# A change to a kernel

A Trainium2 kernel in raw Bass. Each change is traced through the code before it is run; then its result is given, and at the end why.

## The inputs

From the reference program:

~~~python
D_MODEL = 1024
BATCH = 1
SEQ = 256
DEPTH = 2
N_MIXERS = 2
CONV_WIDTH = 3
HEAD_DIM = 64
N_Q_HEADS = D_MODEL // HEAD_DIM
N_KV_HEADS = 4
GROUP = N_Q_HEADS // N_KV_HEADS
WINDOW = 128
BLOCK = 128
D_FF = ((8 * D_MODEL // 3 + 255) // 256) * 256
QKV_WIDTH = (N_Q_HEADS + 2 * N_KV_HEADS) * HEAD_DIM
N_CONV_LAYERS = (DEPTH + 1) // 2
N_ATTN_LAYERS = DEPTH // 2
EPS = 1e-6
DEPTH_2 = 1
N_HEADS = 8
HEAD_DIM_2 = D_MODEL // N_HEADS
ATTN_WIDTH = N_HEADS * HEAD_DIM_2
ROT_DIM = HEAD_DIM_2 // 4
ROPE_THETA = 500000.0
MOBA_BLOCK = 256
MOBA_TOPK = 3
Q_CHUNK = 32
LRU_WIDTH = D_MODEL
LRU_BLOCKS = 4
LRU_BLOCK_WIDTH = LRU_WIDTH // LRU_BLOCKS
CONV_WIDTH_2 = 4
LRU_C = 8.0
D_FF_2 = 4 * D_MODEL
NORM_EPS = 1e-6
MASK_VALUE = -1e30
SPLITS = (ATTN_WIDTH, 2 * ATTN_WIDTH, 3 * ATTN_WIDTH,
          3 * ATTN_WIDTH + LRU_WIDTH, 3 * ATTN_WIDTH + 2 * LRU_WIDTH,
          3 * ATTN_WIDTH + 2 * LRU_WIDTH + D_MODEL)
IN_COLS = 3 * ATTN_WIDTH + 2 * LRU_WIDTH + 2 * D_MODEL
def setup_inputs(seed=0):
    out = dict(first_inputs(seed))
    for name, value in second_inputs(seed + 1).items():
        if name != "x":
            out[name + "_2"] = value
    return out
def setup_inputs(seed=0):
    import zlib
    import numpy as np
    out = dict(_drawn_inputs(seed))
    spreads = {}
    factors = {'attn_q_gain': 5.0,
     'attn_k_gain': 4.958,
     'attn_sinks': 27.234,
     'conv_b_2': 3.382,
     'b_rg_a_2': 58.897,
     'b_rg_i_2': 33.669,
     'mlp_post_norm_2': 2.728}
    for name, (base, spread) in spreads.items():
        noise = np.random.default_rng([zlib.crc32(name.encode()), seed]).standard_normal(out[name].shape)
        drawn = base * np.exp(spread * noise) if base else spread * noise
        out[name] = jnp.asarray(drawn.astype(out[name].dtype))
    for name, factor in factors.items():
        out[name] = (out[name] * factor).astype(out[name].dtype)
    return out
~~~

## The kernel

This version passes the check below. Parts that the changes do not touch are left out, as marked.

~~~python
from contextlib import ExitStack
import concourse.bass as bass
from concourse import mybir
import numpy as np
F32 = mybir.dt.float32
F32R = mybir.dt.float32r
ACT = mybir.ActivationFunctionType
ALU = mybir.AluOpType
AX = mybir.AxisListType
P = 128
TOK = 256
D = 1024
KT = D // P
WARMING = 9
EPS = 1e-6
FF = 2816
FT = FF // P
HEADS1, KV1, HD1 = 16, 4, 64
HEADS2, HD2 = 8, 128
FF2 = 4096
ROT = 32
ROWS = 48
PIECE = 8 * P
# ... lines 24 to 31 left out
B0, T0 = {}, {}
_b = _t = 0
for _name, _n in BODIES:
    B0[_name], T0[_name] = _b, _t
# ... lines 36 to 56 left out
def vec_columns():
    at, out = 0, {}
# ... lines 59 to 67 left out
PAIRS1 = HEADS1 // 2
def head1(i):
    tile, half = divmod(i, 2)
    return 4 * (2 * (tile // 4) + half) + tile % 4
def build(nc, bias_in_dram, x_in, stream, vecs_in, sinks_in, cons_in, out):
    with ExitStack() as ctx:
        sb = lambda n, s, d=F32: ctx.enter_context(nc.sbuf_tensor(n, s, d))
# ... lines 75 to 79 left out
        xa = sb("xa", [P, KT, 2, TOK], F32R)
        xb = sb("xb", [P, KT, 2, TOK], F32R)
        spill = sb("spill", [P, 4, TOK])
# ... lines 83 to 85 left out
        sq = sb("sq", [P, 2, TOK])
        ssum = sb("ssum", [P, TOK])
        lnms = sb("lnms", [P, TOK])
        rbc = sb("rbc", [P, TOK])
# ... lines 90 to 93 left out
        kgain = sb("kgain", [P, 1])
# ... lines 95 to 104 left out
        den = sb("den", [P, 2, 4])
        esink = sb("esink", [P, 2, 4])
        rden = sb("rden", [P, 2, 4])
# ... lines 108 to 116 left out
        sb1 = lambda n, s: region1.enter_context(nc.sbuf_tensor(n, s, F32))
        qkv = sb1("qkv", [P, 12, TOK])
        lnk = sb1("lnk", [P, 2, TOK])
        kinv = sb1("kinv", [P, 2, TOK])
        vtok = sb1("vtok", [P, 2, TOK])
        sc1 = sb1("sc1", [P, 2, 2, 3 * P])
        pr1 = sb1("pr1", [P, 2, 2, 3 * P])
        pt1 = sb1("pt1", [P, 2, 3 * P])
        lnq = sb1("lnq", [P, 32])
        rq = sb1("rq", [P, 32])
        sb1("unused1", [P, 22 * 2 * TOK - (12 + 2 + 2 + 2) * TOK - 2 * 2 * 2 * 384 - 2 * 384 - 64])
        bias = sb1("bias", [P, HEADS1, 3 * P])
# ... lines 129 to 141 left out
        sc2 = sb2("sc2", [P, 2, 3 * P])
        pr2 = sb2("pr2", [P, 2, 3 * P])
        pt2 = sb2("pt2", [P, 2, 3 * P])
        region2.close()
        mix = q2
        bank = [ctx.enter_context(nc.psum_tensor(f"bank{i}", [P, 512], F32)) for i in range(8)]
        STAT, ATT, OUT = 4, 5, 7
        con = lambda name, n, rows=P: cons[0:rows, CON[name]:CON[name] + n]
        vec = lambda name, i: vecs[:, VEC[name] + i:VEC[name] + i + 1]
        small_in = sem("small_in")
        vecs_loaded = sem("vecs_loaded")
        x_loaded = [sem("x_loaded0"), sem("x_loaded1")]
        first_raw = [sem("first_raw0"), sem("first_raw1")]
        raw_loaded = [sem("raw_loaded0"), sem("raw_loaded1")]
        hi_ready = sem("hi_ready")
        lo_ready = sem("lo_ready")
        piece_done = sem("piece_done")
        spilled = sem("spilled")
# ... lines 160 to 163 left out
        emptied = sem("emptied")
# ... lines 165 to 169 left out
        sq_added = sem("sq_added")
# ... lines 171 to 181 left out
        kgain_ready = sem("kgain_ready")
        nsinks_ready = sem("nsinks_ready")
        bias_in = sem("bias_in")
        head_sq = sem("head_sq")
        head_stat = sem("head_stat")
        head_ln = sem("head_ln")
        head_inv = sem("head_inv")
        k_ready = sem("k_ready")
        v_turned = sem("v_turned")
        v_ready = sem("v_ready")
        scores = sem("scores")
        masked = sem("masked")
# ... lines 194 to 196 left out
        exped = sem("exped")
        den_step = sem("den_step")
# ... lines 199 to 201 left out
        pt_ready = sem("pt_ready")
        att_out = sem("att_out")
        att_copied = sem("att_copied")
        att_hi = sem("att_hi")
        att_lo = sem("att_lo")
# ... lines 207 to 241 left out
        SPLIT = {"mix0": 0, "cy": 8, "ffn0": 16, "hid0": 24, "mix1": 46, "ffn1": 54, "hid1": 62, "pre2": 84,
                 "mpre": 92, "hid2": 100}
        SCALED = {"bx": 0, "up0": 16, "up1": 38}
        NORM = {"mix0": 0, "ffn0": 1, "mix1": 2, "ffn1": 3, "pre2": 4, "post2": 5, "mpre": 6, "mpost": 7}
        LATE = {NORM[name] for name in ("mix0", "post2", "mpre", "mpost")}
        SQ0 = [sum(6 if m in LATE else 7 for m in range(n)) for n in range(9)]
        R0 = 4 * B0["x2"]
        AT = {name: 4 * B0[name] - R0 for name in ("x2", "q2", "k2", "rg", "v2", "g2", "ga", "gl", "ba")}
        CONV_AT = AT["q2"] - 4
        HEAD_AT = AT["v2"] + 5
        DST = {"x2": xl, "q2": q2, "k2": k2, "g2": g2, "ga": ga, "gl": gl}
        def segment_of(r):
# ... lines 254 to 259 stand in the diff
            i, odd = divmod(r - HEAD_AT, 3)
            return i if not odd and 0 <= i < HEADS2 else None
        def repeat(eng, count, body):
            if count >= 3:
# ... lines 264 to 270 left out
        def _(sp):
            sp.dma_start(vecs[:], vecs_in).then_inc(vecs_loaded, 16)
            sp.dma_start(x[:, 0:4, :], x_in[:, 0:4, :]).then_inc(x_loaded[0], 16)
            for p in range(4):
                at = chunk_offset(p // 2)
                src = stream[at:at + 2 * P * PIECE].rearrange("(p n) -> p n", p=P)
                half = slice(p % 2 * PIECE, (p % 2 + 1) * PIECE)
# ... lines 278 to 281 left out
            def load(b, h, offset, size, waits):
                if waits:
                    if h == 1:
                        sp.wait_ge(lo_ready, 4 * b - 4)
# ... lines 286 to 289 left out
                src = stream[bass.ds(offset, P * size)].rearrange("(p n) -> p n", p=P)
# ... lines 291 to 318 left out
        def _(pe):
            def blocks(slot, X, tiles, dst, first, last, at=0):
                narrow = dst[:, 0:TOK]
                for i0 in range(0, len(tiles), 2):
                    pair = [(i, tiles[i]) for i in range(i0, min(i0 + 2, len(tiles)))]
                    for i, k in pair:
                        if dst.shape[1] == 2 * TOK:
                            pe.matmul(dst, whi[:, slot, at + i, :], X[:, k, :, :], start=first and i == 0, stop=False)
                        else:
                            pe.matmul(narrow, whi[:, slot, at + i, :], X[:, k, 0, :], start=first and i == 0,
                                      stop=False)
                            pe.matmul(narrow, whi[:, slot, at + i, :], X[:, k, 1, :], start=False, stop=False)
                    for i, k in pair:
# ... lines 332 to 339 stand in the diff
                pe.wait_ge(sq_added, SQ0[norm + 1])
                ins = pe.matmul(bank[STAT][:, 0:TOK], con("ones", P), ssum[:], start=True, stop=norm not in LATE)
                if norm in LATE:
                    pe.wait_ge(squared, 8 * norm + 8)
                    ins = pe.matmul(bank[STAT][:, 0:TOK], con("ones", P), sq[:, 1, :], start=False, stop=True)
                ins.then_inc(stat_ready, 1)
            def keep_warm(count):
                for _ in range(count):
                    pe.matmul(bank[ATT][:, 0:TOK], con("ones", P), cons[:, 0:TOK], start=True, stop=True)
            def first_body(name, X, norm, split, split_at, order):
                seen = 0
                for step in order:
                    if step == "norm":
                        if norm is not None:
                            stat(norm)
                        continue
                    a, b, p = step
                    n, tile = 4 * B0[name] + p, T0[name] + p
                    if a == 0:
                        pe.wait_ge(lo_ready, n + 1)
                        if tile >= 4:
                            pe.wait_ge(emptied, tile - 3)
                    for k in range(a, b):
                        if k >= seen:
                            pe.wait_ge(split, split_at + k + 1)
                            seen = k + 1
                        ins = blocks(p, X, [k], acc(p, name in S0), k == 0, k == KT - 1, at=k)
                    if b == KT:
                        ins.then_inc(piece_done, 1)
# ... lines 369 to 381 left out
            def gated_down(name, split_at):
                for q in range(24):
# ... lines 384 to 386 left out
                    pe.wait_ge(lo_ready, n + 1)
# ... lines 388 to 391 left out
                    if c != 1:
                        pe.wait_ge(emptied, tile - 3)
                    blocks(n % 4, hid, range(k0, k0 + kts), acc(tile, c < 2), c != 1, c >= 1)\
                        .then_inc(piece_done, 1)
            pe.wait_ge(warm_ready, 1)
            for i in range(WARMING):
                pe.matmul(bank[ATT][:, 0:TOK], pt1[:, 0, 0:P], pt1[:, 1, 0:TOK], start=True, stop=True)
            first_body("bx", xa, NORM["mix0"], split_lo, SPLIT["mix0"], AS_LOADED)
            rest("bx", xa)
            def c_tiles():
                for i in range(8):
                    pe.wait_ge(lo_ready, 4 * B0["c"] + i + 1)
                    pe.wait_ge(emptied, T0["c"] + i - 3)
                    blocks(i % 4, xa, range(8), acc(i), True, True).then_inc(piece_done, 1)
            c_tiles()
            first_body("o", xb, None, split_lo, SPLIT["cy"], STAIR)
            rest("o", xb)
# ... lines 409 to 451 stand in the diff
                pe.wait_ge(normed, i + 1)
                if i >= 1:
                    pe.wait_ge(pt_ready, i)
                for h in range(2):
                    for j in range(3):
                        ins = pe.transpose(bank[ATT + h][:, j * P:(j + 1) * P], pr1[:, i % 2, h, j * P:(j + 1) * P],
                                           con("ident", P))
                ins.then_inc(pt_turned, 1)
            def values1(i):
                pe.wait_ge(pt_ready, i + 1)
                if i >= 2:
                    pe.wait_ge(att_copied, i - 1)
                for h in range(2):
                    o = bank[STAT if i % 2 == 0 else OUT][64 * h:64 * h + 64, :]
                    g = 2 * (i // 4) + h
                    v = [vtok[:, tb, g * 64:g * 64 + 64] for tb in range(2)]
                    pt = pt1[:, h, :]
                    pe.matmul(o[:, 0:P], v[0], pt[:, 0:P], start=True, stop=True)
# ... lines 470 to 497 stand in the diff
            gated_down("dn1", SPLIT["hid1"])
            def turn_v(t):
                pe.wait_ge(emptied, T0["v2"] + t + 1)
                if t >= 1:
                    pe.wait_ge(v2_ready, t)
                for tb in range(2):
                    ins = pe.transpose(bank[STAT][:, tb * P:(tb + 1) * P], vfm[:, t % 2, tb * P:(tb + 1) * P],
                                       con("ident", P))
                ins.then_inc(v2_turned, 1)
            def scores2(i):
                h = PAIRS1 + i
                pe.wait_ge(roped, 8 + i + 1)
                if i >= 2:
                    pe.wait_ge(masked, h - 1)
# ... lines 512 to 517 left out
            def turn2(i):
                h = PAIRS1 + i
                pe.wait_ge(probs, i + 1)
                if i >= 1:
                    pe.wait_ge(pt_ready, h)
                else:
                    pe.wait_ge(v2_ready, 8)
                for j in range(3):
                    ins = pe.transpose(bank[STAT][:, j * P:(j + 1) * P], pr2[:, i % 2, j * P:(j + 1) * P],
# ... lines 527 to 549 left out
            for r in range(4, AT["ba"]):
                n = R0 + r
                pe.wait_ge(lo_ready, n + 1)
                if AT["rg"] <= r < AT["v2"]:
# ... lines 554 to 561 left out
                    for m in range(4):
                        t = 4 * (part % 2) + m
                        ins = blocks(r % 4, xb, [t // 2 * 2, t // 2 * 2 + 1], rg_acc(part, m), True, True, at=2 * m)
# ... lines 565 to 585 left out
            for q in range(32):
                g, c, m = q // 8, q // 2 % 4, q % 2
                n, tile = 4 * B0["mdn"] + q, T0["mdn"] + 4 * g + m + (2 if c == 3 else 0)
                pe.wait_ge(lo_ready, n + 1)
                if q in (0, 6):
                    pe.wait_ge(split_lo, SPLIT["hid2"] + (24 if q == 0 else 32))
                if c in (0, 3):
                    pe.wait_ge(emptied, tile - 3)
                blocks(n % 4, hid, range(8 * c, 8 * c + 8), acc(tile, c < 3), c in (0, 3), c >= 2)\
                    .then_inc(piece_done, 1)
            stat(NORM["mpost"])
        @block.scalar
        def _(act):
            def round_weights(b, p, kts=8, free=True):
                if free:
                    if p % 2 == 0:
                        act.wait_ge(raw_loaded[p // 2], 16 * b + 16)
                    act.wait_ge(piece_done, 4 * b + p - 3)
                slot = (b % 2) * 2 + p // 2
                src = raw[:, slot, (p % 2) * kts * P:(p % 2 + 1) * kts * P]
                act.activation(whi[:, p, 0:kts, :].rearrange("p k m -> p (k m)"), src, ACT.Copy)\
                   .then_inc(hi_ready, 1)
# ... lines 608 to 616 stand in the diff
                elif norm > 0 and t == 0:
                    act.wait_ge(sq_added, SQ0[norm])
                elif norm > 0:
                    act.wait_ge(stat_ready, norm)
                act.activation(sq[:, t % 2, :], src, ACT.Square).then_inc(squared, 1)
            def norm_tile(t, gain, norm):
                act.activation(xa[:, t, 0, :], x[:, t, :], ACT.Copy, scale=vec(gain, t)).then_inc(split_hi, 1)
                square(t, norm, x[:, t, :])
            LOGS = "natural_log_exp_and_others"
            def rms(norm):
                act.wait_ge(stat_ready, norm + 1)
                act.activation(lnms[:], bank[STAT][:, 0:TOK], ACT.Ln, scale=1.0 / D, bias=EPS).then_inc(ln_ready, 1)
                act.wait_ge(ln_ready, norm + 1)
                act.activation(rbc[:], lnms[:], ACT.Exp, scale=-0.5).then_inc(rbc_ready, 1)
            act.preload_act_table_set(LOGS)
            act.wait_ge(vecs_loaded, 16)
            def first_tiles(tiles):
                for t in tiles:
                    act.activation(xa[:, t, 0, :], x[:, t, :], ACT.Copy, scale=vec("mix0", t)).then_inc(split_hi, 1)
# ... lines 636 to 686 left out
            def gated_up(name, norm, layer):
                base = 22 * layer
                def body(i):
                    for p in range(4):
# ... lines 691 to 699 left out
                        else:
                            act.wait_ge(hval_ready, base + 2 * i + p - 1)
                            act.activation(hid[:, 2 * i + p - 2, 0, :], z[:, p, :], ACT.Copy).then_inc(split_hi, 1)
                body(0)
                repeat(act, 10, lambda i: body(i + 1))
            def gated_down(name, gain, norm):
                act.preload_act_table_set(LOGS)
                for q in range(24):
# ... lines 708 to 711 left out
                    next_weights(4 * B0[name] + q)
                    if name == "dn0":
                        decay_constant(q)
                    if c == 2:
                        act.wait_ge(emptied, T0[name] + 4 * g + 2 + m + 1)
                        norm_tile(t, gain, norm)
# ... lines 718 to 754 stand in the diff
                    act.wait_ge(pt_turned, i - 1)
                act.wait_ge(negmax, i + 1)
                for b in range(2):
                    cols = slice(0, P) if b == 0 else slice(P, 3 * P)
                    for h in range(2):
                        j = 2 * b + h
                        act.activation(pr1[:, s, h, cols], sc1[:, s, h, cols], ACT.Exp, bias=nmx[:, s, j:j + 1],
                                       accum_out=den[:, s, j:j + 1])
                act.activation(esink[:, s, :], mx[:, s, :], ACT.Exp).then_inc(exped, 1)
            def copy_turned1(i):
                act.wait_ge(pt_turned, i + 1)
                if i >= 1:
                    act.wait_ge(att_out, i)
# ... lines 768 to 787 stand in the diff
                if i >= 2:
                    act.wait_ge(pt_turned, h - 1)
                act.activation(pr[:, s, 0:P], sc[:, s, 0:P], ACT.Exp, bias=nmx[:, s, 0:1],
                               accum_out=den[:, s, 0:1])
                act.activation(pr[:, s, P:3 * P], sc[:, s, P:3 * P], ACT.Exp, bias=nmx[:, s, 1:2],
                               accum_out=den[:, s, 1:2]).then_inc(exped, 1)
            def copy_turned(i, pt):
                h = PAIRS1 + i
                act.wait_ge(pt_turned, h + 1)
                if i >= 2:
                    act.wait_ge(att_out, h - 1)
                act.activation(pt[:, i % 2, :], bank[STAT][:, 0:3 * P], ACT.Copy).then_inc(pt_ready, 1)
            residual_part("wo", "ffn1", NORM["ffn1"])
            gated_up("up1", NORM["ffn1"], 1)
            gated_down("dn1", "pre2", NORM["pre2"])
            def beside(r):
                if 0 <= r - CONV_AT < 16:
                    t = (r - CONV_AT) // 2
                    if r % 2 == 0:
                        act.wait_ge(emptied, T0["x2"] + t + 1)
# ... lines 808 to 810 left out
                        act.activation(conv_acc(t), xl[:, t, 0:TOK], ACT.Identity, scale=vec("conv2", t),
                                       bias=vec("convb2", t)).then_inc(tap0, 1)
                    if r % 2 == 0 and t >= 1:
                        act.wait_ge(taps, 3 * t)
                        act.activation(xb[:, t - 1, 0, :], xc[:, t - 1, :], ACT.Copy).then_inc(xc_hi, 1)
                if r == CONV_AT + 16:
                    act.wait_ge(taps, 24)
                    act.activation(xb[:, 7, 0, :], xc[:, 7, :], ACT.Copy).then_inc(xc_hi, 1)
# ... lines 819 to 825 stand in the diff
                            act.wait_ge(roped, j - 1)
                        act.activation(rtmp[0:16, j % 2, :], src[32:48, 0:TOK], ACT.Copy)
                        act.activation(rtmp[32:48, j % 2, :], src[0:16, 0:TOK], ACT.Copy).then_inc(rot_out, 1)
                if 0 <= r - AT["v2"] - 1 < 8:
                    t = r - AT["v2"] - 1
                    act.wait_ge(v2_turned, t + 1)
                    act.activation(vtok2[:, :, t * P:(t + 1) * P],
                                   bank[STAT][:, 0:TOK].rearrange("p (a b) -> p a b", a=2), ACT.Copy)\
                       .then_inc(v2_ready, 1)
                if 0 <= r - AT["v2"] < 16:
                    t, odd = divmod(r - AT["v2"], 2)
                    if not odd:
# ... lines 838 to 843 left out
                        act.activation(rr[:, t, :], rr[:, t, :], ACT.Exp, scale=nlam8[:, t:t + 1]).then_inc(a_ready, 1)
                    else:
                        act.wait_ge(a_ready, t + 1)
                        act.activation(sq[:, t % 2, :], rr[:, t, :], ACT.Square).then_inc(a2_ready, 1)
                if r - AT["v2"] in (16, 17):
                    half = slice(0, 6) if r == AT["v2"] + 16 else slice(6, KT)
                    act.wait_ge(m_step, 6 if r == AT["v2"] + 16 else KT)
                    act.activation(xl[:, half, 0:TOK], xl[:, half, 0:TOK], ACT.Sqrt).then_inc(mult_ready, 1)
# ... lines 852 to 865 left out
            for r in range(AT["ba"]):
                n = R0 + r
                if AT["rg"] <= r < AT["v2"]:
# ... lines 869 to 871 left out
                    for m in range(4):
                        t = 4 * (part % 2) + m
                        act.activation((rr if part < 2 else ga)[:, t, :], rg_acc(part, m), ACT.Sigmoid,
                                       bias=vec("ba" if part < 2 else "bi", t)).then_inc(rg_emptied, 1)
# ... lines 876 to 929 left out
            for q in range(32):
# ... lines 931 to 935 left out
                if q // 2 % 4 == 3:
                    act.wait_ge(emptied, T0["mdn"] + 4 * (q // 8) + q % 2 + 3)
                    square(t, NORM["mpost"], mres[:, t, :])
                    if t >= 6:
                        act.wait_ge(squared, 8 * NORM["mpost"] + t + 1)
                        act.activation(mres[:, t, :], mres[:, t, :], ACT.Copy, scale=vec("mpost", t))\
                           .then_inc(gained, 1)
            rms(NORM["mpost"])
        @block.vector
        def _(dve):
            def rest_weights(b, p, kts=8, free=True):
                dve.wait_ge(hi_ready, 4 * b + p + 1)
                if free:
                    dve.wait_ge(piece_done, 4 * b + p - 3)
                slot = (b % 2) * 2 + p // 2
                src = raw[:, slot, (p % 2) * kts * P:(p % 2 + 1) * kts * P]
                dve.tensor_tensor(wlo[:, p, 0:kts, :].rearrange("p k m -> p (k m)"), src,
                                  whi[:, p, 0:kts, :].rearrange("p k m -> p (k m)").bitcast(F32), ALU.subtract)\
                   .then_inc(lo_ready, 1)
# ... lines 955 to 962 stand in the diff
            def scale_sum(tile, at, slot):
                dve.wait_ge(emptied, tile + 1)
                dve.tensor_tensor(z[:, slot, :], z[:, slot, :], rbc[:], ALU.mult).then_inc(scaled, 1)
            def scale_tile(n, slot, dst, by=None):
                dve.wait_ge(piece_done, n + 1)
                dve.tensor_tensor(dst, acc(slot), rbc[:] if by is None else by, ALU.mult).then_inc(emptied, 1)
            def rms(norm):
                dve.wait_ge(rbc_ready, norm + 1)
            def norm_lo(t, gain, split_at):
                dve.wait_ge(split_hi, split_at + t + 1)
                dve.scalar_tensor_tensor(out=xa[:, t, 1, :], in0=x[:, t, :], scalar=vec(gain, t),
                                         in1=xa[:, t, 0, :].bitcast(F32), op0=ALU.mult, op1=ALU.subtract)\
# ... lines 975 to 978 left out
            dve.scalar_tensor_tensor(out=kgain[:], in0=vec("qg", 0), scalar=HD1 ** -0.5, in1=vec("kg", 0),
                                     op0=ALU.mult, op1=ALU.mult).then_inc(kgain_ready, 1)
# ... lines 981 to 1068 left out
            def gated_up(name, norm, layer):
                base = 22 * layer
                split_at = SPLIT["hid0"] if layer == 0 else SPLIT["hid1"]
                def body(i):
                    for p in range(4):
# ... lines 1074 to 1081 left out
                        else:
                            dve.wait_ge(emptied, tile + 1)
# ... lines 1084 to 1094 left out
            def gated_down(name, gain, split_at):
                for q in range(24):
# ... lines 1097 to 1103 left out
                    next_weights(4 * B0[name] + q)
                    if name == "dn0":
                        decay_constant(q)
                    if c == 2:
                        norm_lo(t, gain, split_at)
# ... lines 1109 to 1151 stand in the diff
                                         in1=nsinks[:, 4 * i:4 * i + 4], op0=ALU.mult, op1=ALU.min)\
                   .then_inc(nmx_ready, 1)
                dve.wait_ge(nmx_ready, i + 1)
                dve.tensor_tensor(mx[:, s, :], nmx[:, s, :], sinks[:, 4 * i:4 * i + 4], ALU.add).then_inc(negmax, 1)
            def denominators(i):
                s = i % 2
                dve.wait_ge(exped, i + 1)
                dve.tensor_tensor(den[:, s, :], den[:, s, :], esink[:, s, :], ALU.add).then_inc(den_step, 1)
# ... lines 1160 to 1169 stand in the diff
            dve.memset(rtmp[:], 0.0)
            dve.memset(xl[:, :, 0:3], 0.0).then_inc(pad2_ready, 1)
            def mask2(i):
                s, h = i % 2, PAIRS1 + i
                dve.wait_ge(scores, h + 1)
                if i >= 2:
                    dve.wait_ge(exped, h - 1)
                dve.scalar_tensor_tensor(out=sc2[:, s, :], in0=bank[ATT + s][:, 0:3 * P], scalar=HD2 ** -0.5,
                                         in1=con("mask", 3 * P), op0=ALU.mult, op1=ALU.add).then_inc(masked, 1)
                dve.wait_ge(masked, h + 1)
# ... lines 1180 to 1182 left out
                dve.tensor_scalar(nmx[:, s, :], mx[:, s, :], -1.0, None, ALU.mult).then_inc(negmax, 1)
            def normalise2(i):
                s, h = i % 2, PAIRS1 + i
                dve.wait_ge(exped, h + 1)
                dve.reciprocal(rden[:, s, :], den[:, s, :]).then_inc(den_step, 1)
                dve.wait_ge(den_step, 2 * PAIRS1 + i + 1)
# ... lines 1189 to 1327 left out
        def _(pool):
# ... lines 1329 to 1348 left out
            def gates(name, norm, layer):
                base = 22 * layer
                pool.wait_ge(rbc_ready, norm + 1)
                def body(i):
                    for m in range(2):
# ... lines 1354 to 1356 left out
                        pool.tensor_tensor(gate[:, m, :], act1[:, m, :], rbc[:], ALU.mult).then_inc(gate_ready, 1)
# ... lines 1358 to 1361 left out
            def products(i):
                for m in range(2):
                    pool.wait_ge(scaled, 4 * i + 3 + m)
                    pool.tensor_tensor(u[:, 2 * i + m, 2:TOK + 2], z[:, m, :], z[:, 2 + m, :], ALU.mult)\
                        .then_inc(u_ready, 1)
            def scaled_conv(t0):
                for t in (t0, t0 + 1):
                    pool.wait_ge(conv_step, 2 * t0 + 3 + t - t0)
                    pool.tensor_tensor(cv[:, t, :], cv[:, t, :], rbc[:], ALU.mult).then_inc(cv_ready, 1)
# ... lines 1371 to 1376 left out
            add_squares(NORM["ffn0"])
            gates("up0", NORM["ffn0"], 0)
            down("dn0", NORM["mix1"])
            def attention_lo(i):
# ... lines 1381 to 1387 stand in the diff
                    pool.wait_ge(den_step, 2 * i + 2)
                    for b in range(2):
                        cols, n = (slice(0, P), P) if b == 0 else (slice(P, 3 * P), 2 * P)
                        ins = pool.tensor_tensor(pr1[:, s, :, cols], pr1[:, s, :, cols],
# ... lines 1392 to 1399 stand in the diff
            def rope(j):
                src, t = (q2, j) if j < 8 else (k2, j - 8)
                rows = src[0:ROWS, t, :]
                pool.wait_ge(rot_out, j + 1)
                pool.tensor_tensor(rtmp[:, j % 2, :], rtmp[:, j % 2, :], rsin[:], ALU.mult).then_inc(rot_prod, 1)
                pool.wait_ge(rot_prod, j + 1)
                pool.tensor_tensor(rows, rows, rtmp[:, j % 2, :], ALU.add).then_inc(roped, 1)
            pool.wait_ge(rbc_ready, NORM["pre2"] + 1)
            pool.tensor_copy(rcos[:], rbc[:]).then_inc(tables_ready, 1)
            pool.tensor_tensor(rsin[:], con("sin", TOK, ROWS), rbc[0:ROWS, :], ALU.mult)
            pool.wait_ge(tables_ready, 1)
            pool.tensor_tensor(rcos[0:ROWS, :], rcos[0:ROWS, :], con("cos", TOK, ROWS), ALU.mult)\
# ... lines 1412 to 1415 left out
            def gated_input(t):
                pool.wait_ge(rg_emptied, 8 + t + 1)
                pool.tensor_tensor(xc[:, t, :], xc[:, t, :], ga[:, t, :], ALU.mult).then_inc(ix_ready, 1)
            for t in range(KT):
                gated_input(t)
            for k in range(KT):
                pool.wait_ge(mult_ready, 1 if k < 6 else 2)
                pool.wait_ge(ix_ready, k + 1)
                pool.tensor_tensor(xl[:, k, 0:TOK], xl[:, k, 0:TOK], xc[:, k, :], ALU.mult).then_inc(bx_ready, 1)
# ... lines 1425 to 1452 left out
def _stream(w):
    out = []
    def columns(m, cols, rows=slice(0, D)):
        out.append(_chunk(m, rows, cols))
    def cols(start):
# ... lines 1458 to 1476 left out
    qkv = w["attn_w_qkv"][0]
# ... lines 1478 to 1480 left out
    wo = w["attn_w_o"][0][order]
# ... lines 1482 to 1486 left out
    for name in ("x2", "q2", "k2", "rg", "v2", "g2", "ga", "gl"):
# ... lines 1488 to 1491 left out
        else:
            rows = np.arange(D).reshape(HEADS2, HD2)
            if name in ("q2", "k2"):
                rows = rows[:, list(range(16)) + list(range(32, 48)) + list(range(16, 32)) + list(range(48, HD2))]
            rows = rows.reshape(-1)
# ... lines 1497 to 1507 left out
def _constants():
# ... lines 1509 to 1515 left out
    half = ROT // 2
# ... lines 1517 to 1526 left out
    before = np.where(k > q, q + P - k, BIG)
# ... lines 1528 to 1563 left out
~~~

## The check

Each version is built for the chip and then run in the instruction-level simulator with its race detector on. The run must end, and the outputs must be finite and agree with the reference within bounds. A version can fail by a data race, a semaphore race, a deadlock, NaN or inf, wrong values, a read of memory that it has not written, or a refusal by the build. The simulator fills memory that was never written with NaN and refuses most reads of bytes that still belong to an earlier tile. The race detector takes semaphore waits and drains, with what follows from them, as order. Queue order serves between TensorE's matmuls and transposes, except in the row-tile case below; on another engine it does not order a compute instruction's write after an earlier compute instruction's read, whatever the distance. It also counts as data races, when nothing orders them, two engines on one PSUM bank and 32-partition quadrant, reads included; two matmuls from different row tiles of one tiling mode into one bank and quadrant; and two Pool instructions in which different Q7 cores both read or both write the same 16 partitions, the cores being counted from each operand's start partition. A wait on an engine's compute instruction covers its earlier compute instructions. Most reads of SBUF or PSUM bytes last written under another tensor's name are refused, padding included.

## Change 1, to the kernel above

~~~diff
--- before.py
+++ after.py
@@ -254,6 +254,8 @@
             return [name for name in AT if AT[name] <= r][-1]
         def rg_acc(part, m):
             return bank[4 + 2 * (part % 2) + m // 2][:, m % 2 * TOK:(m % 2 + 1) * TOK]
+        def q_bank(t):
+            return bank[t if t < 4 else 2 + t % 2][:, 0:TOK]
         def conv_acc(t):
             return bank[ATT + t % 2][:, 0:TOK]
         def head_of(r):
@@ -332,8 +334,9 @@
                         ins = pe.matmul(narrow, wlo[:, slot, at + i, :], X[:, k, 0, :],
                                         start=False, stop=last and i == len(tiles) - 1)
                 return ins
+            ring = bank[0:4]
             def acc(i, wide=False):
-                return bank[i % 4][:, 0:2 * TOK if wide else TOK]
+                return ring[i % 4][:, 0:2 * TOK if wide else TOK]
             def stat(norm):
                 if norm == 0:
                     pe.wait_ge(small_in, 32)
@@ -409,43 +412,48 @@
             first_body("up0", xa, NORM["ffn0"], split_lo, SPLIT["ffn0"], STAIR)
             rest("up0", xa)
             gated_down("dn0", SPLIT["hid0"])
-            def head_sums(i):
-                t = i - 1
-                if 0 <= t < 2:
-                    pe.wait_ge(head_sq, t + 1)
+            def head_sums(t):
+                j = t if t < 2 else t - 2
+                pe.wait_ge(head_sq, j + 1)
+                if t < 2:
                     pe.matmul(bank[ATT + t][:, 0:TOK], con("half", P), sq[:, t, :],
                               start=True, stop=True).then_inc(head_stat, 1)
-                if 4 <= t < 12:
-                    pe.wait_ge(head_sq, t - 1)
+                else:
                     for tb in range(2):
                         at = TOK + 4 * (t - 4) + 2 * tb
                         ins = pe.matmul(bank[STAT][:, at:at + 2], sq[:, t % 2, tb * P:(tb + 1) * P],
                                         con("half", P)[:, 0:P:P // 2], start=True, stop=True)
                     ins.then_inc(head_stat, 1)
+            def q_tile(t, half):
+                if half == 0:
+                    pe.wait_ge(lo_ready, 4 * B0["qkv"] + t + 1)
+                    pe.wait_ge(emptied, T0["qkv"] + (t - 1 if t < 6 else t - 1))
+                ins = blocks(t % 4, xa, range(4 * half, 4 * half + 4), q_bank(t), half == 0, half == 1, at=4 * half)
+                if half == 1:
+                    ins.then_inc(piece_done, 1)
             first_body("qkv", xa, NORM["mix1"], split_lo, SPLIT["mix1"], STAIR)
-            for i in range(4, 12):
-                pe.wait_ge(lo_ready, 4 * B0["qkv"] + i + 1)
-                pe.wait_ge(emptied, T0["qkv"] + i - 3)
-                blocks(i % 4, xa, range(8), acc(i), True, True).then_inc(piece_done, 1)
-                if i < 6:
-                    head_sums(i - 3)
-                if i == 6:
-                    pe.wait_ge(emptied, T0["qkv"] + 4)
-                    for f in range(2):
-                        for tb in range(2):
-                            ins = pe.transpose(bank[OUT][:, (2 * tb + f) * P:(2 * tb + f + 1) * P],
-                                               qkv[:, 2 + f, tb * P:(tb + 1) * P], con("ident", P))
-                    ins.then_inc(v_turned, 1)
-                head_sums(i if i >= 5 else 0)
-            head_sums(12)
+            for half in range(2):
+                q_tile(4, half)
+            head_sums(0)
+            head_sums(1)
+            for half in range(2):
+                q_tile(5, half)
+            pe.wait_ge(emptied, T0["qkv"] + 4)
+            for f in range(2):
+                for tb in range(2):
+                    ins = pe.transpose(bank[OUT][:, (2 * tb + f) * P:(2 * tb + f + 1) * P],
+                                       qkv[:, 2 + f, tb * P:(tb + 1) * P], con("ident", P))
+            ins.then_inc(v_turned, 1)
+            head_sums(4)
             def scores1(i):
-                if i >= 2:
-                    pe.wait_ge(masked, i - 1)
+                if i >= 1:
+                    pe.wait_ge(masked, i)
+                pe.wait_ge(emptied, T0["qkv"] + 4 + i + 1)
                 for cols, q_cols, k_cols in ((slice(0, P), slice(0, P), slice(0, P)),
                                              (slice(P, 3 * P), slice(P, 2 * P), slice(0, 2 * P))):
                     for h in range(2):
                         rows = slice(64 * h, 64 * h + 64)
-                        ins = pe.matmul(bank[2 * (i % 2) + h][:, cols], qkv[rows, 4 + i, q_cols],
+                        ins = pe.matmul(bank[h][:, cols], qkv[rows, 4 + i, q_cols],
                                         qkv[rows, i // 4, k_cols], start=True, stop=True)
                 ins.then_inc(scores, 1)
             def turn1(i):
@@ -470,28 +478,36 @@
                     pe.matmul(o[:, P:2 * P], v[0], pt[:, P:2 * P], start=True, stop=False)
                     ins = pe.matmul(o[:, P:2 * P], v[1], pt[:, 2 * P:3 * P], start=False, stop=True)
                 ins.then_inc(att_out, 1)
-            pe.wait_ge(emptied, T0["qkv"] + 12)
             pe.wait_ge(k_ready, 2)
             pe.wait_ge(v_ready, 1)
-            scores1(0)
-            for s in range(PAIRS1 + 2):
-                if s >= 2:
-                    turn1(s - 2)
-                if s + 1 < PAIRS1:
-                    scores1(s + 1)
-                if s == 2:
-                    pe.wait_ge(head_inv, 3)
-                if s == PAIRS1 + 1:
-                    first_body("wo", xb, None, att_lo, 0, [(0, 5, 3), (4, 5, 0), (4, 5, 1), (4, 5, 2)])
-                if s >= 2:
-                    values1(s - 2)
-                if s == PAIRS1 - 1:
-                    pe.wait_ge(masked, PAIRS1 - 1)
-                    first_body("wo", xb, None, att_lo, 0, [(0, 4, 0), (0, 4, 1)])
-                if s == PAIRS1:
+            for s in range(PAIRS1 + 1):
+                if s < PAIRS1:
+                    scores1(s)
+                if s < 6:
+                    q_tile(s + 6, 0)
+                if s == 6:
+                    ring = bank[2:4] + bank[0:2]
+                    pe.wait_ge(emptied, T0["qkv"] + 11)
+                    first_body("wo", xb, None, att_lo, 0, [(0, 4, 0)])
+                if s == 7:
+                    first_body("wo", xb, None, att_lo, 0, [(4, 5, 0), (4, 5, 1)])
+                if s == 8:
                     pe.wait_ge(masked, PAIRS1)
-                    first_body("wo", xb, None, att_lo, 0, [(0, 4, 2)])
-            first_body("wo", xb, None, att_lo, 0, [(5, 6, p) for p in range(4)] + [(6, 8, p) for p in range(4)])
+                    first_body("wo", xb, None, att_lo, 0, [(0, 5, 2), (0, 5, 3)])
+                if s >= 1:
+                    turn1(s - 1)
+                if s < 7:
+                    head_sums(s + 5)
+                if s < 6:
+                    q_tile(s + 6, 1)
+                if s == 6:
+                    pe.wait_ge(emptied, T0["qkv"] + 12)
+                    first_body("wo", xb, None, att_lo, 0, [(0, 4, 1)])
+                if s == 8:
+                    first_body("wo", xb, None, att_lo, 0, [(5, 6, p) for p in range(4)])
+                if s >= 1:
+                    values1(s - 1)
+            first_body("wo", xb, None, att_lo, 0, [(6, 7, p) for p in range(4)] + [(7, 8, p) for p in range(4)])
             rest("wo", xb)
             first_body("up1", xa, NORM["ffn1"], split_lo, SPLIT["ffn1"], STAIR)
             rest("up1", xa)
@@ -608,9 +624,10 @@
             def next_weights(n):
                 if n + 4 < 4 * ALL_BODIES:
                     round_weights((n + 4) // 4, n % 4, blocks_of(n + 4))
+            ring = bank[0:4]
             def spill_tile(n, slot):
                 act.wait_ge(piece_done, n + 1)
-                act.activation(spill[:, slot, :], bank[slot][:, TOK:2 * TOK], ACT.Copy).then_inc(spilled, 1)
+                act.activation(spill[:, slot, :], ring[slot][:, TOK:2 * TOK], ACT.Copy).then_inc(spilled, 1)
             def square(t, norm, src):
                 if t >= 2:
                     act.wait_ge(sq_added, SQ0[norm] + max(1, t - 2))
@@ -718,37 +735,37 @@
             residual_part("o", "ffn0", NORM["ffn0"])
             gated_up("up0", NORM["ffn0"], 0)
             gated_down("dn0", "mix1", NORM["mix1"])
-            for t in range(12):
-                n = 4 * B0["qkv"] + t
+            def head_square(t):
+                j = t if t < 2 else t - 2
+                act.wait_ge(emptied, T0["qkv"] + t + 1)
+                if j >= 2:
+                    act.wait_ge(head_stat, j - 1)
+                else:
+                    act.wait_ge(sq_added, SQ0[NORM["mix1"] + 1])
+                act.activation(sq[:, t % 2, :], qkv[:, t, :], ACT.Square).then_inc(head_sq, 1)
+            def head_rstd(i):
+                cols = slice(4 * i, 4 * i + 4)
+                act.wait_ge(head_stat, 3 + i)
+                act.activation(lnq[:, cols], bank[STAT][:, TOK + 4 * i:TOK + 4 * i + 4], ACT.Ln, scale=1.0 / HD1,
+                               bias=EPS).then_inc(head_ln, 1)
+                act.wait_ge(head_ln, 3 + i)
+                act.activation(rq[:, cols], lnq[:, cols], ACT.Exp, scale=-0.5).then_inc(head_inv, 1)
+            for t in range(6):
                 if t == 0:
                     rms(NORM["mix1"])
-                if t < 11:
-                    next_weights(n)
+                next_weights(4 * B0["qkv"] + t)
                 if t not in (2, 3):
-                    j = t if t < 2 else t - 2
-                    act.wait_ge(emptied, T0["qkv"] + t + 1)
-                    if j >= 2:
-                        act.wait_ge(head_stat, j - 1)
-                    else:
-                        act.wait_ge(sq_added, SQ0[NORM["mix1"] + 1])
-                    act.activation(sq[:, t % 2, :], qkv[:, t, :], ACT.Square).then_inc(head_sq, 1)
-                if t == 11:
-                    next_weights(n)
-                if t == 6:
+                    head_square(t)
+                if t == 4:
                     for j in range(2):
                         act.wait_ge(head_stat, j + 1)
                         act.activation(lnk[:, j, :], bank[ATT + j][:, 0:TOK], ACT.Ln, scale=1.0 / HD1, bias=EPS)\
                            .then_inc(head_ln, 1)
                         act.wait_ge(head_ln, j + 1)
                         act.activation(kinv[:, j, :], lnk[:, j, :], ACT.Exp, scale=-0.5).then_inc(head_inv, 1)
-                if t == 7:
-                    act.wait_ge(v_turned, 1)
-                    act.activation(vtok[:].rearrange("p a b -> p (a b)"), bank[OUT][:, :], ACT.Copy)\
-                       .then_inc(v_ready, 1)
-            act.wait_ge(head_stat, 10)
-            act.activation(lnq[:], bank[STAT][:, TOK:TOK + 32], ACT.Ln, scale=1.0 / HD1, bias=EPS).then_inc(head_ln, 1)
-            act.wait_ge(head_ln, 3)
-            act.activation(rq[:], lnq[:], ACT.Exp, scale=-0.5).then_inc(head_inv, 1)
+            act.wait_ge(v_turned, 1)
+            act.activation(vtok[:].rearrange("p a b -> p (a b)"), bank[OUT][:, :], ACT.Copy).then_inc(v_ready, 1)
+            head_rstd(0)
             def exps1(i):
                 s = i % 2
                 if i >= 2:
@@ -768,20 +785,27 @@
                 for h in range(2):
                     ins = act.activation(pt1[:, h, :], bank[ATT + h][:, 0:3 * P], ACT.Copy)
                 ins.then_inc(pt_ready, 1)
-            for s in range(PAIRS1 + 3):
-                if 2 <= s <= PAIRS1 + 1:
-                    copy_turned1(s - 2)
-                if s >= 3:
-                    i = s - 3
-                    act.wait_ge(att_out, i + 1)
-                    if i >= 2:
-                        act.wait_ge(att_lo, i - 1)
-                    act.activation(z[:, i % 2, :], bank[STAT if i % 2 == 0 else OUT][:, 0:TOK], ACT.Copy)\
-                       .then_inc(att_copied, 1)
-                    act.wait_ge(att_copied, i + 1)
-                    act.activation(xb[:, i, 0, :], z[:, i % 2, :], ACT.Copy).then_inc(att_hi, 1)
+            def copy_out1(i):
+                act.wait_ge(att_out, i + 1)
+                if i >= 2:
+                    act.wait_ge(att_lo, i - 1)
+                act.activation(z[:, i % 2, :], bank[STAT if i % 2 == 0 else OUT][:, 0:TOK], ACT.Copy)\
+                   .then_inc(att_copied, 1)
+                act.wait_ge(att_copied, i + 1)
+                act.activation(xb[:, i, 0, :], z[:, i % 2, :], ACT.Copy).then_inc(att_hi, 1)
+            for s in range(PAIRS1 + 2):
+                if s >= 2:
+                    copy_out1(s - 2)
+                if 1 <= s <= PAIRS1:
+                    copy_turned1(s - 1)
+                if s < 7:
+                    head_rstd(s + 1)
                 if s < PAIRS1:
                     exps1(s)
+                if s < 6:
+                    next_weights(4 * B0["qkv"] + s + 6)
+                    head_square(s + 6)
+            ring = bank[2:4] + bank[0:2]
             def exps(i, sc, pr):
                 h, s = PAIRS1 + i, i % 2
                 act.wait_ge(negmax, h + 1)
@@ -819,7 +843,7 @@
                 for first, at in ((0, AT["q2"] + 1), (8, AT["k2"] + 1)):
                     if 0 <= r - at < 8:
                         j = first + r - at
-                        src, t = bank[j % 4], j % 8
+                        src, t = ring[j % 4], j % 8
                         act.wait_ge(emptied, T0["q2" if j < 8 else "k2"] + t + 1)
                         act.wait_ge(pad2_ready, 1)
                         if j >= 2:
@@ -955,8 +979,9 @@
             def next_weights(n):
                 if n + 4 < 4 * ALL_BODIES:
                     rest_weights((n + 4) // 4, n % 4, blocks_of(n + 4))
+            ring = bank[0:4]
             def acc(i):
-                return bank[i % 4][:, 0:TOK]
+                return ring[i % 4][:, 0:TOK]
             def sum_tile(at, slot, dst):
                 dve.wait_ge(spilled, at + 1)
                 dve.tensor_tensor(dst, acc(slot), spill[:, slot, :], ALU.add).then_inc(emptied, 1)
@@ -1109,43 +1134,35 @@
             residual_part("o", "ffn0", SPLIT["ffn0"])
             gated_up("up0", NORM["ffn0"], 0)
             gated_down("dn0", "mix1", SPLIT["mix1"])
-            for t in range(12):
-                if t == 0:
-                    rms(NORM["mix1"])
-                scale_tile(4 * B0["qkv"] + t, t, qkv[:, t, :])
-                if t < 11:
-                    next_weights(4 * B0["qkv"] + t)
-                if t in (6, 7):
-                    j = t - 6
-                    dve.wait_ge(head_inv, j + 1)
-                    dve.wait_ge(kgain_ready, 1)
-                    dve.scalar_tensor_tensor(out=qkv[:, j, :], in0=qkv[:, j, :], scalar=kgain[:], in1=kinv[:, j, :],
-                                             op0=ALU.mult, op1=ALU.mult).then_inc(k_ready, 1)
-            dve.wait_ge(head_inv, 3)
+            def scale_head(t):
+                dve.wait_ge(piece_done, 4 * B0["qkv"] + t + 1)
+                dve.tensor_tensor(qkv[:, t, :], q_bank(t), rbc[:], ALU.mult).then_inc(emptied, 1)
+            rms(NORM["mix1"])
+            for t in range(5):
+                scale_head(t)
+                next_weights(4 * B0["qkv"] + t)
+            for j in range(2):
+                dve.wait_ge(head_inv, j + 1)
+                dve.wait_ge(kgain_ready, 1)
+                dve.scalar_tensor_tensor(out=qkv[:, j, :], in0=qkv[:, j, :], scalar=kgain[:], in1=kinv[:, j, :],
+                                         op0=ALU.mult, op1=ALU.mult).then_inc(k_ready, 1)
+            scale_head(5)
             dve.wait_ge(bias_in, 16)
             dve.wait_ge(nsinks_ready, 1)
             def mask1(i):
                 s = i % 2
                 dve.wait_ge(scores, i + 1)
-                if i >= 2:
-                    dve.wait_ge(exped, i - 1)
+                dve.wait_ge(head_inv, 3 + i)
                 for b in range(2):
                     cols = slice(0, P) if b == 0 else slice(P, 3 * P)
                     for h in range(2):
                         j = 4 * i + 2 * b + h
-                        ins = dve.scalar_tensor_tensor(out=sc1[:, s, h, cols], in0=bank[2 * s + h][:, cols],
+                        ins = dve.scalar_tensor_tensor(out=sc1[:, s, h, cols], in0=bank[h][:, cols],
                                                        scalar=rq[:, j:j + 1], in1=bias[:, 2 * i + h, cols],
                                                        op0=ALU.mult, op1=ALU.add)
                 ins.then_inc(masked, 1)
-                if i >= 1:
-                    dve.wait_ge(exped, i)
-                    dve.tensor_tensor(den[:, 1 - s, :], den[:, 1 - s, :], esink[:, 1 - s, :], ALU.add)\
-                       .then_inc(den_step, 1)
                 dve.wait_ge(masked, i + 1)
                 dve.tensor_reduce(mx[:, s, 0:2], sc1[:, s, :, 0:P], AX.X, ALU.max)
-                if i >= 1:
-                    dve.wait_ge(den_step, 2 * i - 1)
-                    dve.reciprocal(rden[:, 1 - s, :], den[:, 1 - s, :]).then_inc(den_step, 1)
                 dve.tensor_reduce(mx[:, s, 2:4], sc1[:, s, :, P:3 * P], AX.X, ALU.max).then_inc(maxed, 1)
                 dve.wait_ge(maxed, i + 1)
                 dve.scalar_tensor_tensor(out=nmx[:, s, :], in0=mx[:, s, :], scalar=-1.0,
@@ -1160,10 +1177,15 @@
                 dve.wait_ge(den_step, 2 * i + 1)
                 dve.reciprocal(rden[:, s, :], den[:, s, :]).then_inc(den_step, 1)
             for s in range(PAIRS1):
+                if s >= 1:
+                    denominators(s - 1)
                 mask1(s)
-                if s == 0:
-                    next_weights(4 * B0["qkv"] + 11)
+                if s < 7:
+                    next_weights(4 * B0["qkv"] + s + 5)
+                if s < 6:
+                    scale_head(s + 6)
             denominators(PAIRS1 - 1)
+            ring = bank[2:4] + bank[0:2]
             residual_part("wo", "ffn1", SPLIT["ffn1"])
             gated_up("up1", NORM["ffn1"], 1)
             gated_down("dn1", "pre2", SPLIT["pre2"])
@@ -1381,7 +1403,7 @@
                 pool.wait_ge(att_hi, i + 1)
                 pool.tensor_tensor(xb[:, i, 1, :], z[:, i % 2, :], xb[:, i, 0, :].bitcast(F32), ALU.subtract)\
                     .then_inc(att_lo, 1)
-            for i in range(PAIRS1 + 2):
+            for i in range(PAIRS1 + 1):
                 if i < PAIRS1:
                     s = i % 2
                     pool.wait_ge(exped, i + 1)
@@ -1392,8 +1414,8 @@
                                                  rden[:, s, 2 * b:2 * b + 2].unsqueeze(2).to_broadcast([P, 2, n]),
                                                  ALU.mult)
                     ins.then_inc(normed, 1)
-                if i >= 2:
-                    attention_lo(i - 2)
+                if i >= 1:
+                    attention_lo(i - 1)
             add_squares(NORM["ffn1"])
             gates("up1", NORM["ffn1"], 1)
             down("dn1", NORM["pre2"])
~~~

### Trace

1. Hunks in order.
 - q_bank(t): banks 0-3 for t<4, then bank 2+t%2.
 - PE acc reads through ring.
 - PE qkv part: head_sums(t) is re-indexed (STAT columns TOK+, sq, head_sq, head_stat). q_tile halves are added (piece_done, emptied, lo_ready). scores1 uses only banks 0 and 1 (masked).
 - PE pair loop: scores, q tiles 6..11, head_sums 5..11, turns, values and the wo pieces interleave. ring rotates to banks 2,3,0,1.
 - ACT ring in spill_tile. head_square and head_rstd: one small Ln/Exp on STAT per pair (lnq, rq, head_ln, head_inv). The pair loop becomes copy_out1, copy_turned1, head_rstd, exps1, weights, head_square.
 - ACT rope source reads ring[j % 4].
 - DVE ring, scale_head, and mask1 waiting on head_inv 3+i. The denominators move before mask1, and q tiles move into the pair loop.
 - Pool: attention_lo lags by one pair, not two.

2. q tile banks. `pe.wait_ge(emptied, T0["qkv"] + (t - 1 ...))`: t=4 uses bank 2 and waits for 3 tiles, so tile 2 is emptied. t=5 uses bank 3 and waits for 4. t=6 uses bank 2 and waits for 5, so tile 4 is emptied. t=11 waits for 10, which includes tile 9 in bank 3. Weight slot t%4 stays in step with lo_ready. This closes.

3. Scores. Pair 0 writes banks 0 and 1 after emptied +5, so tiles 0 and 1 are out. Pair i waits masked i, and mask1(i-1) is the reader of both banks. Row tile h always goes to bank h, so different row tiles never share a bank. This closes on `pe.wait_ge(masked, i)`.

4. wo accumulators. acc(0) is bank 2, last holding tile 10: `pe.wait_ge(emptied, T0["qkv"] + 11)` covers it. acc(1) is bank 3 with tile 11: the wait for +12 covers it. acc(2) and acc(3) are banks 0 and 1, behind masked 8. The DVE and ACT rings rotate after their qkv parts. Other raw uses of banks 0-3 in ACT may lie in left-out lines; that cannot be settled.

5. Could the interleave deadlock? At s=0 PE needs head_sq 4, which ACT gives at t=5 of its prologue. ACT head_rstd(1) needs head_stat 4, from head_sums(5). ACT next_weights(+6) needs piece_done +7, from q_tile(6,1). head_square(6) needs emptied +7, from DVE scale_head(6) after mask1(0), which needs head_inv 3 and scores 1. At s=1, turn1(0) needs normed 1, from Pool after DVE denominators(0). At s=6, PE needs att_lo 4: values1(3) at s=4, copy_out1(3) at ACT s=5, then Pool i=4. The wait for wo piece 0's lo_ready is met by DVE s=3. At s=8, att_lo 6 comes from values1(5) at s=6 and ACT s=7. Piece 15 comes from ACT s=5 and DVE s=6. No cycle appears.

6. sq reuse. head_square(4) overwrites sq[0] after head_stat 1, head_square(5) overwrites sq[1] after head_stat 2, and head_square(6) overwrites sq[0] after head_stat 3, which is head_sums(4). Ordered.

7. STAT in the prologue. Is the read `bank[STAT][:, TOK + 4 * i:TOK + 4 * i + 4]` by head_rstd(0) kept apart from the next PE write into STAT? ACT order is head_square(5) (head_sq reaches 4), vtok copy (v_ready 1), then head_rstd(0)'s Ln after head_stat 3. PE after head_sums(4) waits k_ready 2, v_ready 1, emptied +5 and lo_ready +7, then in head_sums(5) `pe.wait_ge(head_sq, j + 1)` with t=5, j=3, value 4. The two ACT increments precede the Ln on ACT. k_ready needs only head_inv 2, and emptied +5 and lo_ready +7 come from DVE work before it needs head_inv 3. No PE wait is met only after that Ln. head_sums(5) writes columns 260..263 while the Ln reads 256..259: different bytes, but one bank and the same quadrants. The Trainium skill's PSUM page says two engines collide per bank and quadrant even on disjoint columns. The pair is unordered.

8. Do later head_sums have the same gap? head_sums(6) waits head_sq 5, from head_square(6), which ACT issues after head_rstd(1); a wait on it covers that earlier read. Generally head_rstd(s+1) precedes head_square(s+6), so head_sums(s+6) is ordered behind it. The chain of stats alone is sound from pair 1 on.

9. values1 against head_rstd. At s=1 ACT issues copy_turned1(0) (pt_ready 1), then head_rstd(2), which reads STAT after head_stat 5. PE issues head_sums(6) (head_stat 5), q_tile(7,1), then values1(0) behind `pe.wait_ge(pt_ready, i + 1)`, that is 1. values1(0) writes STAT because i is even. pt_ready 1 precedes the head_rstd(2) read on ACT, and q_tile(7,1) has no wait of its own. Unordered again; s=3 and s=5 repeat it.

10. head_sums against copy_out1. copy_out1(0) reads STAT at ACT s=2. At s=2 PE issues head_sums(7) into STAT after head_sq 6, which comes from head_square(7) at ACT s=1, before that read. turn1(1) waits normed 2 and pt_ready 1, both resting on ACT work of s=1, and masked 2 and emptied +7 do not depend on the copy. A third unordered pair.

11. DVE mask1 drops its exped wait. sc1[s] is read by exps1(i-2), and denominators(i-1) before mask1(i) waits exped i, so the reuse is ordered. rq columns for pair i are written before head_inv 3+i. Pool attention_lo(i-1) waits att_hi, and z[i%2] is rewritten only after att_lo i-1. These close.

12. Weighing. Banks 0-3, weights, scores and progress close. Bank STAT now carries statistics, value outputs and two kinds of ACT reads while PE keeps writing it. The first exposure is head_sums(5) against head_rstd(0), missing an ordering wait on every schedule, followed by values1(0) against head_rstd(2) and head_sums(7) against copy_out1(0). The detector counts two engines on one bank and quadrant as a data race, so the forecast is a reported PSUM bank conflict.

Verdict before the run: it fails with a data race (chance of passing: 4 in 100).

### Result

The version failed with a data race.

~~~text
PsumBankConflict: PSUM bank conflict (core 0): PE WRITE(bank4) and the earlier Activation READ(bank4) both use PSUM bank 4, partitions 0-31, and nothing orders them: the earlier instruction is Activation instruction #304 and engine PE is only synchronized with Activation instructions through #303.
Prior Instruction I-6795 : ACT Activation wait:S[head_stat]>=3 out=[dt.float32@lnq_set:[[32, 128], [1, 4]]] in=[dt.float32@bank4_set+256:[[512, 128], [1, 4]], 0.000001, 0.015625, 0] func=ActivationFunctionType.Ln  update:S[head_ln]++1
Current Instruction I-1888 :  PE Matmult wait:S[head_sq]>=4 out=[dt.float32@bank4_set+260:[[512, 128], [1, 2]]] in=[dt.float32@cons_set+128:[[1280, 128], [64, 2]], dt.float32@sq_set+256:[[512, 128], [1, 128]]] start_tensor_calc=True stop_tensor_calc=True tile_size=(128, 128) tile_position=(0, 0) 
~~~

## Trying a fix

Step 7 found this: the message's read of bank4+256, wait head_stat 3, is head_rstd(0)'s Ln; the write at +260, wait head_sq 4, is head_sums(5). PE reaches Activation #303, not #304. Waits on head_ln and att_copied also cover steps 9 and 10.

~~~diff
--- before.py
+++ after.py
@@ -416,4 +416,8 @@
                 j = t if t < 2 else t - 2
                 pe.wait_ge(head_sq, j + 1)
+                if t >= 5:
+                    pe.wait_ge(head_ln, t - 2)
+                if t >= 7:
+                    pe.wait_ge(att_copied, t - 6)
                 if t < 2:
                     pe.matmul(bank[ATT + t][:, 0:TOK], con("half", P), sq[:, t, :],
@@ -467,4 +471,5 @@
                 ins.then_inc(pt_turned, 1)
             def values1(i):
+                pe.wait_ge(head_ln, min(i + 5, 10))
                 pe.wait_ge(pt_ready, i + 1)
                 if i >= 2:
~~~

head_rstd(i) raises head_ln to i + 3, so head_sums(t) follows head_rstd(t - 5) and values1(i) follows head_rstd(i + 2). The att_copied wait puts head_sums(t) after copy_out1(t - 7). Each awaited ACT step needs only PE work issued earlier, and the last counts, 10 and 5, are reached, so no cycle appears. The remaining risk is a hidden second fault, mainly a left-out raw use of banks 0 to 3 after the ring rotates. Chance of passing: 82 in 100.

The patched version passed the check.

The run confirms that the patched version passes the whole check, not each wait alone; it was not run on a chip. The patch cures the fault: bank 4 and the interleave stay, and each write waits for the read. It adds spare order: for odd i `values1` writes OUT, and for even t `att_copied` names a copy of OUT, so PE waits there for a read of a bank that it is not about to write. The forecast's "values1(i) follows head_rstd(i + 2)" holds only up to i = 5; `head_rstd(7)` is the last.

## Why change 1 failed

The deciding rule comes from the check and the Trainium skill's PSUM page: two engines may not use one bank and quadrant together, even at disjoint columns. Before the change, `act.wait_ge(head_stat, 10)` put the single Ln after all the sums, and PE's removed `pe.wait_ge(head_inv, 3)` kept `values1` behind it. That page measures wrong reads and an error for such overlaps, so a chip could give either; this kernel was not run on one.

The trace in hindsight. Step 7 decided it, naming the pair that the message reports. The failing run settles only that pair. The conflicts of steps 9 and 10 follow from the printed waits but were never run to a report; the patched version orders them too, and its pass shows no further conflict. That pass also bears out steps 4 and 5 for the patched version: its run ended, and no other use of banks 0 to 3 was reported.

To carry over. When one engine's reads of a PSUM bank are interleaved with another engine's writes to the same bank and quadrant, check that each write is ordered after the previous read, even where the columns differ. The order may come from a wait on that read or on a later compute instruction of the reader, or through a chain of waits that starts at one of them.
